# A change to a kernel

A Trainium2 kernel in raw Bass. Each change is traced through the code before it is run; then its result is given, and at the end why.

## The inputs

From the reference program:

~~~python
D_MODEL = 2048
BATCH = 1
SEQ = 256
DEPTH = 1
CHUNK = 64
Q_BLOCK = 128
SSM_WIDTH = 1024
SSM_GROUP = 16
SSM_GROUPS = SSM_WIDTH // SSM_GROUP
SSM_STATE = 64
ATTN_WIDTH = 1024
N_HEADS = 8
HEAD_DIM = ATTN_WIDTH // N_HEADS // 2
V_DIM = 2 * HEAD_DIM
IN_WIDTH = SSM_WIDTH + 3 * ATTN_WIDTH + 2 * D_MODEL
_FF_RAW = -(-8 * D_MODEL // 3)
D_FF = -(-_FF_RAW // 256) * 256
N_BUCKETS = 32
MAX_DISTANCE = 128
RMS_EPS = 1e-6
SUBLN_EPS = 1e-5
DEPTH_2 = 2
CONV_DIM = 512
CONV_K = 3
MLA_HEADS = 8
QK_NOPE = 128
QK_ROPE = 64
QK_HEAD = QK_NOPE + QK_ROPE
V_DIM_2 = 128
MLA_DIM = MLA_HEADS * V_DIM_2
Q_LORA = 512
KV_LORA = 256
ROPE_THETA = 10000.0
RWKV_HEADS = 8
RWKV_N = 64
RWKV_DIM = RWKV_HEADS * RWKV_N
DECAY_LORA = 64
A_LORA = 64
RWKV_SHIFT_SIZES = (RWKV_DIM, DECAY_LORA, RWKV_DIM, RWKV_DIM, A_LORA)
RWKV_SHIFT_DIM = 3 * RWKV_DIM + DECAY_LORA + A_LORA
RWKV_GN_EPS = 64e-5
MIX_DIM = CONV_DIM + MLA_DIM + RWKV_DIM
IN_TOTAL = sum(IN_SIZES)
LN_EPS = 1e-5
def setup_inputs(seed=0):
    out = dict(first_inputs(seed))
    for name, value in second_inputs(seed + 1).items():
        if name != "x":
            out[name + "_2"] = value
    return out
def setup_inputs(seed=0):
    import zlib
    import numpy as np
    out = dict(_drawn_inputs(seed))
    spreads = {}
    factors = {'norm1_w': 2.839,
     'lam_re': 64.0,
     'lam_im': 33.704,
     'log_step': 23.081,
     'ssm_b_re': 45.528,
     'ssm_b_im': 45.331,
     'ssm_c_re': 47.096,
     'ssm_c_im': 47.136,
     'b_glu': 8.0,
     'q_norm_w': 5.386,
     'k_norm_w': 5.582,
     'lambda_k1': 2.677,
     'lambda_k2': 4.225,
     'subln_w': 5.797,
     'norm2_w': 3.679,
     'q_norm_g_2': 8.0,
     'kv_norm_g_2': 8.0,
     'rwkv_w0_2': 3.111,
     'rwkv_w2_2': 5.172,
     'rwkv_k_k_2': 64.0,
     'rwkv_k_a_2': 5.894,
     'rwkv_gn_g_2': 46.576,
     'rwkv_gn_b_2': 48.081}
    for name, (base, spread) in spreads.items():
        noise = np.random.default_rng([zlib.crc32(name.encode()), seed]).standard_normal(out[name].shape)
        drawn = base * np.exp(spread * noise) if base else spread * noise
        out[name] = __import__('jax').numpy.asarray(drawn.astype(out[name].dtype))
    for name, factor in factors.items():
        out[name] = (out[name] * factor).astype(out[name].dtype)
    return out
~~~

## The kernel

This version passes the check below. Parts that the changes do not touch are left out, as marked.

~~~python
from contextlib import ExitStack
import numpy as np
import concourse.bass as bass
from concourse import mybir
F32 = mybir.dt.float32
F32R = mybir.dt.float32r
I32 = mybir.dt.int32
ALU = mybir.AluOpType
ACT = mybir.ActivationFunctionType
AXX = mybir.AxisListType.X
MUL, ADD, SUB, MAX = ALU.mult, ALU.add, ALU.subtract, ALU.max
T = 256
# ... lines 13 to 25 left out
MATS = ["ident", "flip", "bd", "ones", "si", "eye", "lv01", "lv23", "lv45", "causal", "rot"]
COLS = ["eps6", "eps5", "epsg", "halfpi", "sgn", "nsgn", "par0", "par1", "half0", "half1", "freq"]
NFIRST = 128 * 4 + 3 * T + len(COLS)
NCONST = NFIRST + 128 * (len(MATS) - 4)
# ... lines 30 to 52 left out
class Marks:
    def __init__(self, sem, *names):
        self.sem, self.per, self.made_so_far = sem, len(names), 0
        self.at = {n: i + 1 for i, n in enumerate(names)}
    def __call__(self, name, turn=0):
        return self.sem, self.per * turn + self.at[name]
    def made(self, name, turn=0):
        self.made_so_far += 1
        assert self.made_so_far == self.per * turn + self.at[name], (name, turn)
        return self.sem
class Job:
    def __init__(self, name, W, pieces, KT, home, tokens=False, first=0):
        self.name, self.W, self.pieces, self.KT = name, W, pieces, KT
        self.home, self.tokens, self.first = home, tokens, first
# ... lines 67 to 77 left out
    def until(self, name):
        return self.go(max(self.ends[name] - self.t, 0))
# ... lines 80 to 95 left out
def pair(x, i):
    return flat(x[:, 2 * i:2 * i + 2, :])
# ... lines 98 to 100 left out
def program(nc, A, out, ctx):
    def sem(name):
        return ctx.enter_context(nc.semaphore(name))
    def marks(name, *names):
        return Marks(sem(name), *names)
    arena = ctx.enter_context(nc.sbuf_tensor("arena", [128, ARENA], F32))
    base = nc.lookup_mloc(arena).addr
    posi = ctx.enter_context(nc.sbuf_tensor("posi", [128, T], I32))
# ... lines 109 to 111 left out
    kept = nc.dram_tensor("kept", (2, 2, 128, 2048), F32, kind="Internal").ap()
    at = [0]
# ... lines 114 to 120 left out
    class Pair:
# ... lines 122 to 125 left out
        def lo(self, a, b):
            return self.l[:, a:b]
        def hi_f(self, a, b):
            return self.h[:, a:b].bitcast(F32)
# ... lines 130 to 133 left out
    cst = alloc("cst", NCONST)
# ... lines 135 to 142 left out
    xt = v3(alloc("xt", 4096), 2)
    XX = Pair("XX", 4096)
    RAW, PARTS = 4, 3
# ... lines 146 to 152 left out
    at[0] = (ARENA - 384) // 8 * 8
# ... lines 154 to 189 left out
    at[0] = PHASE
# ... lines 191 to 200 left out
    X1, X2 = v3(alloc("X1", 1024), 8), v3(alloc("X2", 1024), 8)
# ... lines 202 to 208 left out
    at[0] = UNITS
    sets = [{k: alloc(f"u_{k}{i}", n) for k, n in (("fr", 512), ("co", 512), ("si", 512), ("zi", 1024), ("z", 1024), ("p", 1024))}
            for i in range(2)]
    at[0] = SCR
# ... lines 213 to 218 left out
    at[0] = QK
    YP = Pair("YP", 2048)
    at[0] = AFTER
# ... lines 222 to 225 left out
    at[0] = PHASE
    FF = Pair("FF", 44 * T)
    gt = [alloc(f"gt{i}", 512) for i in range(4)]
    at[0] = (ARENA - 1024) // 8 * 8
    ang, nn, cosT, sinT = alloc("ang", T), alloc("nn", T), alloc("cosT", T), alloc("sinT", T)
    at[0] = (ARENA - 1024) // 8 * 8
    csq = alloc("csq", 2 * T)
    at[0] = PHASE
    mixT = v3(flat(xt), 16)
# ... lines 235 to 244 left out
    for c in range(2):
# ... lines 246 to 248 left out
        b["AR"], b["PB"], b["PK"] = alloc(f"r_AR{c}", 1024), alloc(f"r_PB{c}", 1536), flat(mixT[:, 4 + 4 * c:8 + 4 * c, :])
# ... lines 250 to 253 left out
        b["AU"] = [pair(rx, c), pair(kx, c)]
        b["FT"], b["ST"], b["yo"], b["v"] = b["t0"], b["kk"], b["kb"], b["a"]
        RB.append(b)
    at[0] = LAYER
    MXr, MXc = Pair("MXr", 1024), Pair("MXc", 1024)
    at[0] = LOCAL
# ... lines 260 to 266 left out
    at[0] = OWN
    MXa = Pair("MXa", 2048)
    at[0] = LOCAL
    xr, lng, lnb = v3(alloc("xr", 4096), 2), alloc("lng", 2048), alloc("lnb", 2048)
    jobs = []
    def add(name, W, pieces, KT, home, **kw):
        jobs.append(Job(name, W, pieces, KT, home, **kw))
    def cols(name, n, W, c0, KT, home, **kw):
        for c in range(n):
            add(f"{name}{c}", W, [(c0 + 512 * c, 512)], KT, home, **kw)
    w1 = A["w_in"][0]
    cols("u", 2, w1, 0, 16, "AV")
    cols("q", 2, w1, 1024, 16, "AA", tokens=True)
    cols("k", 2, w1, 2048, 16, "AA", tokens=True)
    cols("v", 2, w1, 3072, 16, "AV", tokens=True)
# ... lines 282 to 286 left out
    cols("wo", 4, A["w_out"][0], 0, 16, "VV", tokens=True)
    for c in range(11):
        add(f"fg{c}", A["w_ffn_gate"][0], [(512 * c, 512)], 16, "AA")
        add(f"fu{c}", A["w_ffn_up"][0], [(512 * c, 512)], 16, "VV")
    cols("fd", 4, A["w_ffn_down"][0], 0, 44, "VV", tokens=True)
    for l in range(2):
        W, Wq, Wk = A["w_in_2"][l], A["w_uq_2"][l], A["w_ukv_2"][l]
        add(f"misc{l}", W, [(4416, 64), (5504, 64), (2816, 64), (2816, 64), (2560, 256)], 16, "VA")
        for name, c, home in (("rk", 4480, "VV"), ("rv", 4992, "VV"), ("rr", 3904, "VV"), ("cq", 2048, "AV"),
# ... lines 296 to 304 stand in the diff
            add(f"vn{c}{l}", Wk, [(256 * (4 * c + i) + 128, 128) for i in range(4)], 2, "AV", tokens=True)
        for name, c, home in (("mg1", 3392, "AA"), ("cb", 0, "VV")):
            add(f"{name}{l}", W, [(c, 512)], 16, home)
        for c in range(4):
            add(f"xo{c}{l}", A["w_out_2"][l], [(512 * c, 512)], 16, "VV", first=12, tokens=True)
    STEP, PIECE, ENDS, OF, NA, NV, na, nv, filled = [], [], {}, {}, {}, {}, 0, 0, [0] * RAW
    for i, j in enumerate(jobs):
        j.banks = (0, 1) if i % 2 == 0 else (2, 3)
        for m in range(0, j.KT, 2):
            k, p = (j.first + m) % j.KT, len(PIECE)
            filled[p % RAW] += 16 * len(j.pieces)
            PIECE.append((j, k, filled[p % RAW], m + 2 == j.KT))
            STEP += [(j, k, p, 0, m == 0), (j, k + 1, p, 1, False)]
        OF[j.name], ENDS[j.name], j.over = j, len(STEP), len(PIECE)
        j.freed = []
        for h in j.home:
            na, nv = na + (h == "A"), nv + (h == "V")
            j.freed.append((h, na if h == "A" else nv))
        NA[j.name], NV[j.name] = na, nv
    NP = len(PIECE)
    s_raw = [sem(f"s_raw{i}") for i in range(RAW)]
    s_ones, s_cst, s_pos, s_n1, s_par = sem("s_ones"), sem("s_cst"), sem("s_pos"), sem("s_n1"), sem("s_par")
# ... lines 327 to 332 stand in the diff
    EV = {"A": s_evA, "V": s_evV}
    def freed(j, i):
        h, n = OF[j].freed[i]
        return EV[h], n
# ... lines 337 to 339 left out
    def over(name):
        return s_mm, OF[name].over
    XQ, XS, XA, XD = marks("x_sq", "q"), marks("x_sum", "s"), marks("x_root", "s"), marks("x_diag", "r", "d")
    XTR, NH, NL, LY = marks("x_turn", "t"), marks("x_hi", "h"), marks("x_lo", "l"), marks("ln_y", "y")
    LNS, LNR, LX, YT = marks("ln_stat", "b"), marks("ln_mv", "m", "r"), marks("ln_x", "x"), marks("y_tok", "m", "b")
# ... lines 345 to 371 left out
    BXA, BXV, RXA, RXV = marks("c_hi", "h"), marks("c_lo", "l"), marks("r_hi", "h"), marks("r_lo", "l")
# ... lines 373 to 376 left out
    MOE, MXA, MXV = marks("mo_v", "o"), marks("mo_hi", "h"), marks("mo_lo", "l")
# ... lines 378 to 400 left out
    def _(e):
        e.dma_start(cst[:, 0:NFIRST], A["consts"][:, 0:NFIRST]).then_inc(s_ones, 16)
        for h in range(2):
            for t in range(2):
                c = slice(1024 * h, 1024 * h + 1024)
                e.dma_start(xt[:, t, c], A["x"][0, 128 * t:128 * t + 128, c]).then_inc(s_x[h], 16)
        def weights(p):
# ... lines 408 to 411 left out
            dst, o = raw[r].rearrange("p (t c) -> p t c", t=2), 0
            for c, w in j.pieces:
# ... lines 414 to 420 stand in the diff
        e.dma_start(step, A["log_step"][0].partition_broadcast(128)).then_inc(s_s5, 16)
        for d, name in ((br, "ssm_b_re"), (bi, "ssm_b_im")):
            src = A[name][0].rearrange("(n q) p c -> q p n c", q=2)
# ... lines 424 to 452 stand in the diff
                    e.dma_start(w2a2[0:64, :], A["rwkv_w2_2"][l]).then_inc(s_lora, 16)
                    e.dma_start(w2a2[64:128, :], A["rwkv_a2_2"][l]).then_inc(s_lora, 16)
            weights(p)
        for m in range(8):
            c, t = m // 2, m % 2
            e.wait_ge(*OUT("o", m))
            e.dma_start(out[0, 128 * t:128 * t + 128, 512 * c:512 * c + 512], xr[:, t, 512 * c:512 * c + 512]).then_inc(s_out, 16)
        e.wait_ge(s_out, 16 * 8)
    @blk.tensor
    def _(e):
        at, taken = Pace(ENDS), {}
        def bank(b, s, value):
            if b in taken:
                e.wait_ge(*taken[b])
            taken[b] = (s, value)
        def mm(o, lhsT, rhs, start, stop):
            return e.matmul(o, lhsT, rhs, start=start, stop=stop, skip_group_check=True)
        def operand(j, k):
# ... lines 471 to 483 left out
            elif j.name == "fd0" and k % 2 == 0:
# ... lines 485 to 491 stand in the diff
            elif n == "xo0" and k % 2 == 0:
                if k < 4:
                    e.wait_ge(*BXV("l", 2 * int(l) + k // 2))
                elif k < 12:
                    e.wait_ge(*MXV("l", 4 * int(l) + k // 2 - 2))
                else:
                    e.wait_ge(*RXV("l", 2 * int(l) + k // 2 - 6))
        def moving(j, k):
# ... lines 500 to 508 left out
            if n[:2] in ("nq", "pq"):
# ... lines 510 to 512 left out
            if n[:2] == "xo":
                return MXc.tile(k) if k < 4 else MXa.tile(k - 4) if k < 12 else MXr.tile(k - 12)
            return XX.tile(k)
        def step(t):
            j, k, p, i, first = STEP[t]
            end, w = t + 1 == ENDS[j.name], wp[p % PARTS]
            if first:
                bank(j.banks[0], *freed(j.name, 0))
                bank(j.banks[1], *freed(j.name, 1))
# ... lines 522 to 525 left out
            if j.tokens:
                for h in range(2):
                    (xh, xl), b, c = [x[:, 128 * h:128 * h + 128] for x in moving(j, k)], B[j.banks[h]], (512 * i, 512 * i + 512)
                    mm(b, xh, w.hi(*c), first, False)
                    mm(b, xh, w.lo(*c), False, False)
                    last = mm(b, xl, w.hi(*c), False, end)
            else:
                xh, xl = moving(j, k)
                for m in range(4):
# ... lines 535 to 537 left out
                    last = mm(d, w.lo(*c), xh, False, end)
            if i == 1:
                last.then_inc(s_mm, 1)
        def main(steps):
            for t in steps:
                step(t)
# ... lines 544 to 546 left out
        def turned_x(stage, g):
# ... lines 548 to 551 left out
            elif stage == 2:
                e.wait_ge(*freed(f"fd{g // 2}", 1))
            else:
                e.wait_ge(*LX("x", 2 * (g // 2) + 1))
            for k in range(2):
                for t in range(2):
                    src, o = (xr if stage == 3 else xt)[:, t, 256 * g + 128 * k:256 * g + 128 * k + 128], 256 * k + 128 * t
# ... lines 559 to 577 left out
        e.wait_ge(*ZERO("z"))
        e.transpose(B[5][:, 0:128], prow[0], ident)
# ... lines 580 to 586 stand in the diff
            main(at.share(1.95))
        main(at.until("u1"))
        def s_weights(i):
# ... lines 590 to 594 left out
            e.transpose(B[7][:, 256:384], X1[:, i, :], ident)
            e.transpose(B[7][:, 384:512], X2[:, i, :], ident).then_inc(WTR.made("t", i), 1)
        def s_result(t):
# ... lines 598 to 602 left out
            for m, (w, x, part) in enumerate(((0, "zi", 0), (1, "zi", 1), (2, "p", 1), (1, "p", 0))):
# ... lines 604 to 609 left out
        for t in range(16):
# ... lines 611 to 616 left out
            for part in range(2):
                for k in range(2):
                    rows = slice(32 * (r + k), 32 * (r + k) + 32)
# ... lines 620 to 694 left out
        def r_stage(l, c, i):
# ... lines 696 to 792 left out
            elif 9 <= i < 19:
# ... lines 794 to 801 left out
                blocks(b, X["P"], X["XT"]).then_inc(P_.made(f"xt{lev}", l), 1)
# ... lines 803 to 872 left out
        e.wait_ge(s_cst, 16)
        for l in range(2):
# ... lines 875 to 884 left out
            e.wait_ge(*CQA("k0", l))
            ones(5, csq, True, True).then_inc(CQP.made("k", l), 1)
# ... lines 887 to 893 stand in the diff
                x = pair(qp, i) if i < 2 else kpe
                bank(4 + i, *RV_("a", 3 * l + i))
                mm(B[4 + i][:, 0:256 * n], M["rot"], x, True, True).then_inc(RPE.made("r", 3 * l + i), 1)
            main(at.until(f"vn1{l}"))
            emptied(e, f"kn1{l}")
            main(at.share(2))
            for what, u in MLA_TURNS:
                for c in range(2):
                    h, k = HEADS[c][u], 8 * l + 2 * u + c
                    P, pT, _ = ME[c]
                    if what == "S":
                        b, rw = B[4 + c], slice(64 * (h % 2), 64 * (h % 2) + 64)
# ... lines 906 to 932 left out
    def _(e):
        at = Pace(ENDS)
        tt, ts, stt = e.tensor_tensor, e.tensor_scalar, e.scalar_tensor_tensor
        def lo(d, src, hi):
            return tt(d, src, hi, SUB)
        def split(p):
            r, q = slot_of(p)
            e.wait_ge(s_hi, p + 1)
            lo(wp[q].lo(0, 1024), raw[r], wp[q].hi_f(0, 1024)).then_inc(s_lo, 1)
        def evac(j):
            n, l = j.name[:-1], j.name[-1]
            b = [B[x] for x in j.banks]
            if n not in ("gs", "ga", "glu", "rg", "cg", "mg0", "mg1") and n[:2] != "fg":
                e.wait_ge(*over(j.name))
            if n in HOME:
                c, dst = int(l), HOME[n]
                e.tensor_copy(pair(dst, 2 * c + 1), b[1]).then_inc(s_evV, 1)
            elif n in ("cq", "cc", "pq"):
                e.tensor_copy(pair({"cq": cq, "cc": cu, "pq": qp}[n], 1), b[1]).then_inc(s_evV, 1)
            elif n in ("nq0", "nq1", "kn0", "kn1"):
                e.tensor_copy(pair(qn if n[0] == "n" else kn, 2 * int(n[2]) + 1), b[1]).then_inc(s_evV, 1)
# ... lines 954 to 959 left out
            elif n == "glu":
                c = int(l)
                for i in range(2):
                    m = 2 * c + i
                    e.wait_ge(s_evA, j.freed[i][1])
                    tt(sig[i], sig[i], pair(yT, m), MUL).then_inc(GV.made("g", m), 1)
                    e.wait_ge(*GA("h", m))
                    lo(XX.lo(512 * m, 512 * m + 512), sig[i], XX.hi_f(512 * m, 512 * m + 512)).then_inc(YSL.made("l", m), 1)
            elif n in ("pa", "ps"):
                c = int(l)
                g = sga[:, 4 * c:4 * c + 4, :] if n == "pa" else sgs(c)
                for i in range(2):
                    tt(pair(g, i), pair(g, i), b[i], MUL).then_inc(s_evV, 1)
                if n == "ps":
                    e.wait_ge(*MSA("h", c))
                    w = slice(1024 * c, 1024 * c + 1024)
                    lo(MM.l[:, w], flat(sgs(c)), MM.hi_f(w.start, w.stop)).then_inc(MSV.made("l", c), 1)
# ... lines 977 to 981 left out
            elif n[:2] == "fu":
# ... lines 983 to 987 left out
                for i in range(2):
                    m = 2 * c + i
                    e.wait_ge(*FSA("h", m))
                    lo(FF.lo(512 * m, 512 * m + 512), g[i], FF.hi_f(512 * m, 512 * m + 512)).then_inc(FSV.made("l", m), 1)
# ... lines 992 to 1013 left out
            elif n == "ch":
                e.wait_ge(s_evA, NA[f"cc{l}"])
                e.wait_ge(s_evV, NV[f"cc{l}"])
                for i in range(2):
                    tt(pair(cu, i), pair(cu, i), b[i], MUL).then_inc(s_evV, 1)
                for i in range(2):
                    e.wait_ge(s_evV, j.freed[i][1])
# ... lines 1021 to 1029 left out
            elif n == "cb":
                for i in range(2):
                    m = 2 * int(l) + i
                    e.wait_ge(*CG("g", m))
                    tt(pair(cy, i), pair(cy, i), b[i], MUL).then_inc(s_evV, 1)
                    e.wait_ge(*BXA("h", m))
                    lo(MXc.lo(512 * i, 512 * i + 512), pair(cy, i), MXc.hi_f(512 * i, 512 * i + 512)).then_inc(BXV.made("l", m), 1)
            elif n in ("xo0", "xo1", "xo2", "xo3"):
                c, l = int(n[2]), int(l)
                e.wait_ge(s_xr, 16 * (4 * l + c + 1))
                for i in range(2):
                    x = xr[:, i, 512 * c:512 * c + 512]
                    stt(out=x, in0=x, scalar=4.0 ** 0.25, in1=b[i], op0=MUL, op1=ADD).then_inc(s_evV, 1)
                for i in range(2):
                    m = 4 * i + c
                    e.wait_ge(s_evV, j.freed[i][1])
                    e.bn_stats(bns[:, 6 * m:6 * m + 6], xr[:, i, 512 * c:512 * c + 512]).then_inc(LNS.made("b", 8 * l + 2 * c + i), 1)
        def main(steps):
# ... lines 1048 to 1054 stand in the diff
        def norm(key, x, wkey, dst, fence=0):
            first, n, ev = NORM[key]
# ... lines 1057 to 1062 left out
            for i in range(n + 1):
# ... lines 1064 to 1070 left out
                if i:
                    m = i - 1
                    e.wait_ge(*NHI("h", first + m))
                    lo(dst.lo(512 * m, 512 * m + 512), sqr[m % 2], dst.hi_f(512 * m, 512 * m + 512)).then_inc(NLV.made("l", first + m), 1)
# ... lines 1075 to 1087 left out
        def rest_of_x(stage, g):
            n, b, w = 8 * stage + g, B[4 + g % 4], slice(512 * g, 512 * g + 512)
            e.wait_ge(*NH("h", n))
            if stage < 2:
                for k in range(2):
                    w = slice(512 * g + 256 * k, 512 * g + 256 * k + 256)
                    last = stt(out=XX.lo(w.start, w.stop), in0=b[:, 256 * k:256 * k + 256], scalar=col(("norm1", "norm2")[stage], 2 * g + k),
                               in1=XX.hi_f(w.start, w.stop), op0=MUL, op1=SUB)
            else:
                last = lo(XX.lo(w.start, w.stop), b if stage == 2 else sqr[g % 2], XX.hi_f(w.start, w.stop))
            last.then_inc(NL.made("l", n), 1)
        e.wait_ge(s_ones, 16)
        e.wait_ge(*PCP("c1"))
        e.tensor_copy(pcol[:, 0:16], B[5][:, 0:16]).then_inc(PCV.made("c1"), 1)
# ... lines 1102 to 1111 stand in the diff
        e.tensor_copy(pcol[:, 16:256], B[5][:, 16:256]).then_inc(PCV.made("c2"), 1)
        e.wait_ge(*PCV("c2"))
# ... lines 1114 to 1171 left out
        tt(fi, fi, den, MUL).then_inc(SV.made("fi"), 1)
        e.wait_ge(*SV("fi"))
# ... lines 1174 to 1180 stand in the diff
        tt(m3, m1, m2, SUB).then_inc(SV.made("re"), 1)
        e.wait_ge(*DLA("e"))
# ... lines 1183 to 1221 left out
        for t in range(16):
# ... lines 1223 to 1231 left out
            for k in range(2):
                h = slice(512 * k, 512 * k + 512)
# ... lines 1234 to 1273 left out
        def d_scores(c, u):
# ... lines 1275 to 1292 left out
            for q, w in ((0, slice(0, 128)), (1, slice(128, 384))):
# ... lines 1294 to 1296 left out
            for q, w in ((0, slice(0, 128)), (1, slice(128, 384))):
                last = stt(out=E0[:, w], in0=E0[:, w], scalar=st[:, 2 + q:3 + q], in1=E1[:, w], op0=MUL, op1=SUB)
            last.then_inc(DS.made("p", k), 1)
        for what, u in DIFF_TURNS:
            for c in range(2):
# ... lines 1302 to 1305 left out
                elif what == "N":
# ... lines 1307 to 1311 left out
                    stt(out=pair(aT, p), in0=pair(aT, p), scalar=col("subln"), in1=sd, op0=MUL, op1=MUL).then_inc(ONV.made("o", p), 1)
                if u == 3 and what != "S":
                    i = 2 * (what == "O") + c
                    e.wait_ge(*YSA("h", i))
                    lo(YP.lo(512 * i, 512 * i + 512), pair(yT, i), YP.hi_f(512 * i, 512 * i + 512)).then_inc(YSV.made("l", i), 1)
# ... lines 1317 to 1319 left out
        for i in range(4):
            e.wait_ge(*ASA("h", i))
            lo(XX.lo(2048 + 512 * i, 2560 + 512 * i), pair(aT, i), XX.hi_f(2048 + 512 * i, 2560 + 512 * i)).then_inc(ASV.made("l", i), 1)
        e.wait_ge(s_evA, NA["ga3"])
# ... lines 1324 to 1329 stand in the diff
                rest_of_x(1, g)
            if g > 1:
                main(at.go(2))
        main(at.until("fg2"))
        e.wait_ge(s_pos, 16)
        e.tensor_copy(ang, posi[:, :]).then_inc(ROV.made("c"), 1)
# ... lines 1336 to 1341 left out
        for i, c in enumerate((C1, C2, C3)):
# ... lines 1343 to 1355 left out
        def r_stage(l, c, i):
# ... lines 1357 to 1360 left out
            rc, kc, vc = pair(rx, c), pair(kx, c), pair(vx, c)
# ... lines 1362 to 1414 left out
            elif 9 <= i < 19 and i % 2 == 0:
# ... lines 1416 to 1420 left out
                e.wait_ge(*P_(f"xt{lev}", l))
                tt(X["XT"], X["XT"], b, ADD).then_inc(V_.made(f"xt{lev}", l), 1)
# ... lines 1423 to 1443 left out
            elif i == 27:
# ... lines 1445 to 1457 left out
                tt(pair(mixT, 6 + c), X["yo"], pair(rg, c), MUL).then_inc(V_.made("out", l), 1)
        e.wait_ge(s_cst, 16)
        for l in range(2):
# ... lines 1461 to 1463 left out
            e.wait_ge(s_kept, 16 * (l + 1))
# ... lines 1465 to 1470 left out
            e.wait_ge(s_evA, NA[f"cq{l}"])
            norm(f"cq{l}", cq, f"qg{l}", CQ, 6 + 3 * l)
# ... lines 1473 to 1482 stand in the diff
                d = pair(qp, i) if i < 2 else kp2
                w3 = lambda a: a.rearrange("p (n t) -> p n t", n=n)
# ... lines 1485 to 1487 left out
                tt(w3(rtmp[:, 0:256 * n]), w3(B[4 + i][:, 0:256 * n]), wide3(sinT, n, 256), MUL).then_inc(RV_.made("a", turn), 1)
                e.wait_ge(*RPO("c", turn))
# ... lines 1490 to 1495 stand in the diff
                for c in range(2):
                    h, k = HEADS[c][u], 8 * l + 2 * u + c
# ... lines 1498 to 1513 left out
                    elif what == "O" and u % 2:
# ... lines 1515 to 1518 left out
                        tt(flat(mixT[:, 3 + h:5 + h, :]), B[6 + c], flat(mg[:, h - 1:h + 1, :]), MUL).then_inc(MOE.made("o", m), 1)
                        e.wait_ge(*MXA("h", m))
                        n = 256 * (h - 1)
                        lo(MXa.lo(n, n + 512), pair(mixT, 2 + h // 2), MXa.hi_f(n, n + 512)).then_inc(MXV.made("l", m), 1)
# ... lines 1523 to 1533 left out
            if l == 0:
                at.limit("mg01")
                for g in range(10):
                    c = (g + 1) // 2
                    if g < 8 and (g == 0 or g % 2):
                        for t in range(2):
# ... lines 1540 to 1545 stand in the diff
                        main(at.go(2))
        for m in range(8):
            c, t = m // 2, m % 2
            w = slice(512 * c, 512 * c + 512)
            x = xr[:, t, w]
            e.wait_ge(s_gb, 16 * 16)
            stt(out=x, in0=x, scalar=mv[:, 2 * t:2 * t + 1], in1=lng[:, w], op0=SUB, op1=MUL).then_inc(OA.made("a", m), 1)
            e.wait_ge(*OA("a", m))
            stt(out=x, in0=x, scalar=rs[:, 4 + t:5 + t], in1=lnb[:, w], op0=MUL, op1=ADD).then_inc(OUT.made("o", m), 1)
    @blk.scalar
    def _(e):
        at = Pace(ENDS)
# ... lines 1558 to 1561 left out
        def split(p):
            r, q = slot_of(p)
            e.wait_ge(s_raw[r], PIECE[p][2])
            if p >= PARTS:
                e.wait_ge(s_mm, p - PARTS + 1)
            hi(wp[q].hi(0, 1024), raw[r]).then_inc(s_hi, 1)
# ... lines 1568 to 1572 left out
        def roots(stage):
            e.wait_ge(*XS("s", stage))
            act(rs[:, 2:4], rs[:, 0:2], ACT.Sqrt, bias=K["eps6"], scale=1.0 / 2048).then_inc(XA.made("s", stage), 1)
        def rounded_x(stage, g):
            n, b, w = 8 * stage + g, B[4 + g % 4], slice(512 * g, 512 * g + 512)
# ... lines 1578 to 1594 left out
        def evac(j):
            n, l = j.name[:-1], j.name[-1]
            b = [B[x] for x in j.banks]
            if n not in ("pa", "ps", "wo", "fd", "rk", "rv", "rr", "ch", "cb") and n[:2] not in ("fu", "xo"):
                e.wait_ge(*over(j.name))
            if n in HOME:
                act(pair(HOME[n], 2 * int(l)), b[0], ACT.Copy).then_inc(s_evA, 1)
            elif n in ("cq", "cc", "pq"):
                act(pair({"cq": cq, "cc": cu, "pq": qp}[n], 0), b[0], ACT.Copy).then_inc(s_evA, 1)
            elif n in ("nq0", "nq1", "kn0", "kn1"):
                act(pair(qn if n[0] == "n" else kn, 2 * int(n[2])), b[0], ACT.Copy).then_inc(s_evA, 1)
# ... lines 1606 to 1626 left out
            elif n in ("rg", "mg0", "mg1"):
                for i in range(2):
                    act(pair(rg, i) if n == "rg" else pair(mg, 2 * int(n[2]) + i), b[i], ACT.Silu).then_inc(s_evA, 1)
            elif n == "cg":
                e.wait_ge(*CH("c", 4 * int(l) + 3))
                for i in range(2):
                    act(pair(cu, i), b[i], ACT.Silu).then_inc(s_evA, 1)
# ... lines 1634 to 1647 left out
            elif n == "wo":
                c = int(l)
                for i in range(2):
                    e.wait_ge(s_evV, j.freed[i][1])
# ... lines 1652 to 1658 left out
            elif n[:2] == "fu":
                c = int(j.name[2:])
                for i in range(2):
                    m = 2 * c + i
                    e.wait_ge(s_evV, j.freed[i][1])
# ... lines 1664 to 1668 left out
            elif n == "cb":
                for i in range(2):
                    e.wait_ge(s_evV, j.freed[i][1])
                    hi(MXc.hi(512 * i, 512 * i + 512), pair(cy, i)).then_inc(BXA.made("h", 2 * int(l) + i), 1)
        def main(steps):
            for t in steps:
                j, _, p, i, _ = STEP[t]
                if i:
                    if p + 3 < NP:
                        split(p + 3)
                    if t + 1 == ENDS[j.name]:
                        evac(j)
        def root(b, D, eps, ev):
            act(rsd[:, 0:256], B[b][:, 0:256], ACT.Sqrt, bias=eps, scale=1.0 / D).then_inc(RSA.made("s", ev), 1)
# ... lines 1683 to 1699 left out
        e.preload_act_table(ACT.Sqrt)
        at.limit("gs2")
        for h in range(2):
            for t in range(2):
                e.wait_ge(s_x[h], 32)
                for q in range(2):
                    w = slice(1024 * h + 512 * q, 1024 * h + 512 * q + 512)
                    squares(0, 4 * t + 2 * h + q, 4 * h + 2 * t + q, xt[:, t, w])
        e.wait_ge(s_ones, 16)
# ... lines 1709 to 1722 stand in the diff
            last = act(dt[rows, :], by_parity[rows, q, :], ACT.Exp)
        last.then_inc(SA.made("dt"), 1)
# ... lines 1725 to 1765 left out
        for t in range(16):
# ... lines 1767 to 1773 left out
            if t == 12:
                e.wait_ge(*DA("q", 7))
                act(qkn, qkn, ACT.Sqrt, bias=K["eps6"], scale=1.0 / 64).then_inc(DQ.made("s"), 1)
# ... lines 1777 to 1796 left out
        for what, u in DIFF_TURNS:
            for c in range(2):
# ... lines 1799 to 1806 left out
                elif what == "O":
                    e.wait_ge(*OVP("o", k))
                    act(pair(aT, p), B[6 + c], ACT.Copy).then_inc(OE.made("o", p), 1)
                else:
                    p = 2 * u + c
                    e.wait_ge(*ONP("n", p))
                    act(nrm[c][1], B[4 + c], ACT.Sqrt, bias=K["eps5"], scale=1.0 / 128).then_inc(OSD.made("s", p), 1)
                if u == 3 and what != "S":
                    i = 2 * (what == "O") + c
                    e.wait_ge(*GEL("g"))
                    hi(YP.hi(512 * i, 512 * i + 512), pair(yT, i)).then_inc(YSA.made("h", i), 1)
                main(at.share(2.9))
        main(at.go(10))
        main(at.until("ga3"))
        for i in range(4):
# ... lines 1822 to 1827 stand in the diff
        for g in range(10):
            if g < 8:
# ... lines 1830 to 1845 left out
        def r_stage(l, c, i):
            X, a, b = RB[c], B[4 + 2 * c], B[5 + 2 * c]
            P_, V_, A_, G_ = RT[c], RV[c], RA[c], RG[c]
            if i == 0:
                for key, z, s, bias in (("l1", a, "sg", "w0"), ("l2", b, "a", "a0")):
                    e.wait_ge(*P_(key, l))
                    for j in range(2):
                        w = slice(256 * j, 256 * j + 256)
                        last = act(X[s][:, w], z[:, w], ACT.Sigmoid, bias=col(f"{bias}{l}", 2 * c + j))
                    last.then_inc(A_.made(s, l), 1)
            elif i == 1:
                e.wait_ge(*P_("kk", l))
                act(X["rn"], a[:, 0:8], ACT.Sqrt).then_inc(A_.made("n", l), 1)
# ... lines 1859 to 1892 left out
            elif i == 26:
                e.wait_ge(*P_("var", l))
                act(X["rv"], b[:, 0:8], ACT.Sqrt, bias=K["epsg"], scale=1.0 / 64).then_inc(A_.made("sd", l), 1)
            elif i == 27:
                main(at.until(f"rg{l}"))
        for l in range(2):
            at.limit(f"mg0{l}")
            main(at.until(f"rr{l}"))
            for c, i, w in rwkv_turns():
                if c == 0 and i == 0:
                    e.wait_ge(s_kept, 16 * (l + 1))
                r_stage(l, c, i)
                if c and i == 24:
                    e.wait_ge(*freed(f"cq{l}", 1))
                    e.wait_ge(*ROA("cos"))
                    act(sqr[0], pair(cq, 0), ACT.Square).then_inc(CQA.made("q0", l), 1)
                    act(sqr[1], pair(cq, 1), ACT.Square).then_inc(CQA.made("q1", l), 1)
# ... lines 1910 to 1919 left out
            main(at.until(f"kn1{l}"))
            for i in range(2):
                hi(MXr.hi(512 * i, 512 * i + 512), pair(mixT, 6 + i)).then_inc(RXA.made("h", 2 * l + i), 1)
# ... lines 1923 to 1925 left out
            for what, u in MLA_TURNS:
                for c in range(2):
# ... lines 1928 to 1938 left out
                    elif u % 2:
# ... lines 1940 to 1942 left out
                        e.wait_ge(*over(f"vn1{l}"))
                        hi(MXa.hi(n, n + 512), pair(mixT, 2 + h // 2)).then_inc(MXA.made("h", m), 1)
# ... lines 1945 to 1950 stand in the diff
            if l == 0:
                at.limit("mg01")
# ... lines 1953 to 1958 left out
    def _(e):
        at = Pace(ENDS)
        tt = e.tensor_tensor
        def main(steps):
            for t in steps:
                j = STEP[t][0]
                if t + 1 < ENDS[j.name]:
                    continue
                n, l = j.name[:-1], j.name[-1]
                if n == "ps":
                    c = int(l)
                    for i in range(2):
                        m = 2 * c + i
                        e.wait_ge(s_evV, j.freed[i][1])
                        tt(pair(sgs(c), i), pair(sgs(c), i), pair(sga, m), ADD).then_inc(GSP.made("a", m), 1)
                elif n == "cg":
                    for i in range(2):
                        e.wait_ge(s_evA, j.freed[i][1])
                        tt(pair(cy, i), pair(cy, i), pair(cu, i), MUL).then_inc(CG.made("g", 2 * int(l) + i), 1)
# ... lines 1978 to 1981 left out
            e.dma_start(d, src).then_inc(s_par, 16)
        e.dma_start(tb[0:8, 0:32], A["rel_bias"].rearrange("b h -> h b"), allow_slow_non_contiguous=True).then_inc(s_at, 16)
# ... lines 1984 to 1990 stand in the diff
            last = e.tensor_scalar(X2[:, :, w], X2[:, :, w], K[f"par{q}"], -1.0, MUL, MUL)
        last.then_inc(SSP.made("x"), 1)
# ... lines 1993 to 2003 left out
        for what, u in DIFF_TURNS:
            for c in range(2):
                p = 2 * (u // 2) + c
                if what == "O":
# ... lines 2008 to 2010 left out
                    tt(nrm[c][0], pair(aT, p), pair(aT, p), MUL).then_inc(OQ.made("q", p), 1)
# ... lines 2012 to 2014 left out
        at.limit("wo3")
# ... lines 2016 to 2021 stand in the diff
            AR = n8(X["AR"])
# ... lines 2023 to 2061 left out
        e.wait_ge(s_cst, 16)
        for l in range(2):
# ... lines 2064 to 2075 left out
            emptied(e, f"pq{l}")
            for i in range(3):
                n, turn = 2 if i < 2 else 1, 3 * l + i
                x, d = (pair(qp, i), pair(qp, i)) if i < 2 else (kpe, kp2)
# ... lines 2080 to 2084 left out
            for what, u in MLA_TURNS:
                for c in range(2):
                    if what == "O" and u % 2:
# ... lines 2088 to 2093 stand in the diff
                at.limit("mg01")
                e.wait_ge(*NL("l", 31))
                e.wait_ge(s_gb, 16 * 8)
                for m in range(8):
                    c, t = m // 2, m % 2
                    w = slice(512 * c, 512 * c + 512)
# ... lines 2100 to 2105 stand in the diff
       "positions_2", "w_in_2", "conv_w_2", "q_norm_g_2", "w_uq_2", "kv_norm_g_2", "w_ukv_2", "rwkv_mu_2",
       "rwkv_w0_2", "rwkv_w2_2", "rwkv_a0_2", "rwkv_a2_2", "rwkv_k_k_2", "rwkv_k_a_2", "rwkv_r_k_2", "rwkv_gn_g_2",
       "rwkv_gn_b_2", "w_out_2", "ln_g_2", "ln_b_2"]
def kernel(**inputs):
# ... lines 2110 to 2112 left out
    arrays, aps = {"consts": constants()}, {}
# ... lines 2114 to 2121 left out
~~~

## The check

Each version is built for the chip and then run in the instruction-level simulator with its race detector on. The run must end, and the outputs must be finite and agree with the reference within bounds. A version can fail by a data race, a semaphore race, a deadlock, NaN or inf, wrong values, a read of memory that it has not written, or a refusal by the build. The simulator fills memory that was never written with NaN and refuses most reads of bytes that still belong to an earlier tile.

## Change 1, to the kernel above

~~~diff
--- before.py
+++ after.py
@@ -296,9 +296,9 @@
                               ("rg", 5568, "AA"), ("cc", 512, "AV"), ("ch", 1024, "VV"), ("cg", 1536, "AA"),
                               ("mg0", 2880, "AA")):
             add(f"{name}{l}", W, [(c, 512)], 16, home)
+        add(f"pq{l}", Wq, [(192 * i + 128, 64) for i in range(8)], 4, "AV")
         for c in range(2):
             add(f"nq{c}{l}", Wq, [(192 * (4 * c + i), 128) for i in range(4)], 4, "AV")
-        add(f"pq{l}", Wq, [(192 * i + 128, 64) for i in range(8)], 4, "AV")
         for c in range(2):
             add(f"kn{c}{l}", Wk, [(256 * (4 * c + i), 128) for i in range(4)], 2, "AV")
         for c in range(2):
@@ -327,6 +327,7 @@
     s_x = [sem("s_x0"), sem("s_x1")]
     s_s5, s_at, s_tp, s_hb, s_lora, s_out = (sem("s_s5"), sem("s_at"), sem("s_tp"), sem("s_hb"), sem("s_lora"),
                                              sem("s_out"))
+    s_c5 = sem("s_c5")
     s_kept, s_xr, s_gb = sem("s_kept"), sem("s_xr"), sem("s_gb")
     s_hi, s_lo, s_mm = sem("s_hi"), sem("s_lo"), sem("s_mm")
     s_evA, s_evV, s_fence = sem("s_evA"), sem("s_evV"), sem("s_fence")
@@ -414,7 +415,7 @@
                 src = j.W[128 * k:128 * k + 256, c:c + w].rearrange("(t p) c -> p t c", p=128)
                 e.dma_start(dst[:, :, o:o + w], src).then_inc(s_raw[r], 16)
                 o += w
-        for p in range(3):
+        for p in range(4):
             weights(p)
         for i, name in enumerate(("lam_re", "lam_im")):
             e.dma_start(lam[i][0:32, :], A[name][0].rearrange("(n q) p -> n (q p)", q=2)).then_inc(s_s5, 16)
@@ -424,29 +425,14 @@
             for q in range(2):
                 e.dma_start(d[64 * q:64 * q + 64, :].rearrange("p (n c) -> p n c", n=32), src[q]).then_inc(s_s5, 16)
         cv = lambda n: A[n][0].rearrange("g c p -> (g c) p").rearrange("(i q) p -> q i p", q=128)
-        for d, name in ((X1, "ssm_c_re"), (X2, "ssm_c_im")):
-            for q in range(2):
-                e.dma_start(d[:, :, 64 * q:64 * q + 64], cv(name)).then_inc(s_s5, 16)
-        e.dma_start(posi[:, :], A["positions_2"][0].partition_broadcast(128)).then_inc(s_pos, 16)
-        e.dma_start(cst[:, NFIRST:NCONST], A["consts"][:, NFIRST:NCONST]).then_inc(s_cst, 16)
-        tokens = lambda a: a.rearrange("t p c -> p t c")
-        first_of = lambda name: OF[name].over - OF[name].KT // 2
-        for p in range(3, NP):
-            for l, (name, s, value) in enumerate((("misc0", *freed("fd3", 1)), ("rk1", *YT("b", 7)))):
-                if p == OF[name].over:
-                    e.wait_ge(s, value)
-                    e.dma_start(tokens(kept[l]), xt).then_inc(s_kept, 16)
-            for l in range(2):
-                for c in range(4):
-                    w = slice(512 * c, 512 * c + 512)
-                    if p == first_of(f"xo{c}{l}") + 4:
-                        if c == 0:
-                            e.wait_ge(s_kept, 16 * (l + 1))
-                            e.wait_ge(*MXV("l", 4 * l + 3))
-                        e.dma_start(xr[:, :, w], tokens(kept[l])[:, :, w]).then_inc(s_xr, 16)
-                    elif p == first_of(f"xo{c}{l}") + 6:
-                        e.dma_start(lng[:, w], A["ln_g_2"][l, w].partition_broadcast(128)).then_inc(s_gb, 16)
-                        e.dma_start(lnb[:, w], A["ln_b_2"][l, w].partition_broadcast(128)).then_inc(s_gb, 16)
+        for p in range(4, NP):
+            if p == 6:
+                for d, name in ((X1, "ssm_c_re"), (X2, "ssm_c_im")):
+                    for q in range(2):
+                        e.dma_start(d[:, :, 64 * q:64 * q + 64], cv(name)).then_inc(s_c5, 16)
+            elif p == 8:
+                e.dma_start(posi[:, :], A["positions_2"][0].partition_broadcast(128)).then_inc(s_pos, 16)
+                e.dma_start(cst[:, NFIRST:NCONST], A["consts"][:, NFIRST:NCONST]).then_inc(s_cst, 16)
             for l, name in enumerate(("fd3", "xo30")):
                 if p == OF[name].over + 3:
                     e.wait_ge(*over(name))
@@ -485,7 +471,7 @@
                 e.wait_ge(*FSV("l", k // 2))
             elif n == "misc" and k % 2 == 0:
                 e.wait_ge(*NL("l", 16 + 8 * int(l) + k // 2))
-            elif n == "nq0" and k % 2 == 0:
+            elif n == "pq" and k % 2 == 0:
                 e.wait_ge(*normed(f"cq{l}", k // 2))
             elif n == "kn0" and k % 2 == 0:
                 e.wait_ge(*normed(f"ck{l}", k // 2))
@@ -580,7 +566,7 @@
         e.transpose(B[5][:, 128:256], prow[1], ident).then_inc(PCP.made("c2"), 1)
         main(at.share(1.95 * 4))
         bank(5, *SV("li"))
-        e.wait_ge(s_s5, 16 * 11)
+        e.wait_ge(s_s5, 16 * 7)
         e.transpose(B[5][:, 0:32], lam[0][0:32, :], ident[0:32, 0:32])
         e.transpose(B[5][:, 32:64], lam[1][0:32, :], ident[0:32, 0:32]).then_inc(SLT.made("lam"), 1)
         for _ in range(5):
@@ -887,7 +873,7 @@
             main(at.until(f"cg{l}"))
             main(at.go(6))
             at.limit(f"cb{l}")
-            main(at.until(f"kn1{l}"))
+            main(at.until(f"nq0{l}"))
             emptied(e, f"pq{l}")
             for i in range(3):
                 n = 2 if i < 2 else 1
@@ -1048,7 +1034,7 @@
             for t in steps:
                 j, _, p, i, _ = STEP[t]
                 if i:
-                    if p + 3 < NP:
+                    if p + 3 < NP and not (t + 1 == ENDS[j.name] and j.name in ("wo3", "xo30")):
                         split(p + 3)
                     if t + 1 == ENDS[j.name]:
                         evac(j)
@@ -1102,10 +1088,10 @@
         roots(0)
         e.wait_ge(*PCV("c1"))
         for g in range(10):
+            if g < 3:
+                split(g)
             if g < 8:
                 rest_of_x(0, g)
-            if g < 3:
-                split(g)
             if g > 1:
                 main(at.go(2))
         e.wait_ge(*PCP("c2"))
@@ -1174,7 +1160,7 @@
         b3 = lambda a: a.rearrange("p (n c) -> p n c", n=32)
         wide = lambda a: a.unsqueeze(2).broadcast_to([128, 32, 16])
         main(at.share(1.95))
-        e.wait_ge(s_s5, 16 * 11)
+        e.wait_ge(s_s5, 16 * 7)
         tt(b3(m1), b3(br), wide(fr), MUL)
         tt(b3(m2), b3(bi), wide(fi), MUL).then_inc(SV.made("re2"), 1)
         e.wait_ge(*SV("re2"))
@@ -1324,6 +1310,7 @@
         at.limit("wo3")
         main(at.until("wo3"))
         at.limit("fd3")
+        split(OF["wo3"].over + 2)
         roots(1)
         for g in range(10):
             if g < 8:
@@ -1473,10 +1460,7 @@
             main(at.go(2))
             norm(f"ck{l}", ckv, f"kvg{l}", CK)
             at.limit(f"cb{l}")
-            main(at.until(f"kn1{l}"))
-            for i in range(2):
-                e.wait_ge(*RXA("h", 2 * l + i))
-                lo(MXr.lo(512 * i, 512 * i + 512), pair(mixT, 6 + i), MXr.hi_f(512 * i, 512 * i + 512)).then_inc(RXV.made("l", 2 * l + i), 1)
+            main(at.until(f"nq0{l}"))
             e.wait_ge(*ROA("cos"))
             for i in range(3):
                 n, turn = 2 if i < 2 else 1, 3 * l + i
@@ -1490,6 +1474,9 @@
                 e.wait_ge(*RV_("a", turn))
                 tt(d, d, rtmp[:, 0:256 * n], ADD).then_inc(RV_.made("d", turn), 1)
             main(at.until(f"vn1{l}"))
+            for i in range(2):
+                e.wait_ge(*RXA("h", 2 * l + i))
+                lo(MXr.lo(512 * i, 512 * i + 512), pair(mixT, 6 + i), MXr.hi_f(512 * i, 512 * i + 512)).then_inc(RXV.made("l", 2 * l + i), 1)
             main(at.share(2))
             sc = 192.0 ** -0.5
             for what, u in MLA_TURNS:
@@ -1540,6 +1527,8 @@
                             if c < 4:
                                 x = xr[:, t, 512 * c:512 * c + 512]
                                 ts(x, x, mv[:, 2 * t:2 * t + 1], rs[:, 4 + t:5 + t], SUB, MUL).then_inc(LX.made("x", 2 * c + t), 1)
+                    if g == 1:
+                        split(OF["xo30"].over + 2)
                     if 1 <= g < 9:
                         rest_of_x(3, g - 1)
                     if g > 1:
@@ -1709,14 +1698,14 @@
         roots(0)
         e.wait_ge(*PCV("c1"))
         for g in range(10):
+            if g < 3:
+                split(g)
             if g < 8:
                 rounded_x(0, g)
-            if g < 3:
-                split(g)
             if g > 1:
                 main(at.go(2))
         main(at.share(1.95 * 4))
-        e.wait_ge(s_s5, 16 * 11)
+        e.wait_ge(s_s5, 16 * 7)
         by_parity = step.rearrange("p (n q) -> p q n", q=2)
         for q in range(2):
             rows = slice(64 * q, 64 * q + 64)
@@ -1822,6 +1811,8 @@
             e.wait_ge(*ONV("o", i))
             hi(XX.hi(2048 + 512 * i, 2560 + 512 * i), pair(aT, i)).then_inc(ASA.made("h", i), 1)
         at.limit("wo3")
+        main(at.until("wo2"))
+        e.preload_act_table(ACT.Sqrt)
         main(at.until("wo3"))
         at.limit("fd3")
         roots(1)
@@ -1945,6 +1936,8 @@
                     main(at.share(1.2))
             main(at.until(f"cb{l}"))
             at.limit(f"xo3{l}")
+            main(at.until(f"xo2{l}"))
+            e.preload_act_table(ACT.Sqrt)
             main(at.until(f"xo3{l}"))
             e.wait_ge(*LNR("m", l))
             act(rs[:, 4:6], v3(mv[:, 0:4], 2)[:, :, 1], ACT.Sqrt, bias=K["eps5"], scale=1.0).then_inc(LNA.made("s", l), 1)
@@ -1984,7 +1977,7 @@
         for i, name in enumerate(("lambda_q1", "lambda_k1", "lambda_q2", "lambda_k2")):
             e.dma_start(lamv[:, i, :], A[name][0].partition_broadcast(128)).then_inc(s_at, 16)
         at.limit("gs2")
-        e.wait_ge(s_s5, 16 * 11)
+        e.wait_ge(s_c5, 16 * 4)
         for q in range(2):
             w = slice(64 * q, 64 * q + 64)
             e.tensor_scalar(X1[:, :, w], X1[:, :, w], K[f"par{q}"], None, MUL)
@@ -2016,6 +2009,9 @@
         main(at.until("wo3"))
         at.limit("fd3")
         main(at.until("fd3"))
+        tokens = lambda a: a.rearrange("t p c -> p t c")
+        e.wait_ge(*freed("fd3", 1))
+        e.dma_start(tokens(kept[0]), xt).then_inc(s_kept, 16)
         def r_stage(l, c, i):
             X = RB[c]
             P_, V_, A_, G_ = RT[c], RV[c], RA[c], RG[c]
@@ -2088,6 +2084,15 @@
                         main(at.until(f"mg{HEADS[c][u] // 4}{l}"))
                     main(at.share(1.2))
             main(at.until(f"cb{l}"))
+            e.wait_ge(s_kept, 16 * (l + 1))
+            e.wait_ge(*MXV("l", 4 * l + 3))
+            for c in range(4):
+                w = slice(512 * c, 512 * c + 512)
+                if c:
+                    e.wait_ge(*over(f"xo{c - 1}{l}"))
+                e.dma_start(xr[:, :, w], tokens(kept[l])[:, :, w]).then_inc(s_xr, 16)
+                e.dma_start(lng[:, w], A["ln_g_2"][l, w].partition_broadcast(128)).then_inc(s_gb, 16)
+                e.dma_start(lnb[:, w], A["ln_b_2"][l, w].partition_broadcast(128)).then_inc(s_gb, 16)
             at.limit(f"xo3{l}")
             main(at.until(f"xo3{l}"))
             if l == 0:
@@ -2100,6 +2105,8 @@
                     tt(xt[:, t, w], xr[:, t, w], lng[:, w], MUL).then_inc(YT.made("m", m), 1)
                     e.wait_ge(*YT("m", m))
                     tt(xt[:, t, w], xt[:, t, w], lnb[:, w], ADD).then_inc(YT.made("b", m), 1)
+                e.wait_ge(*YT("b", 7))
+                e.dma_start(tokens(kept[1]), xt).then_inc(s_kept, 16)
 INS = ["x", "norm1_w", "w_in", "lam_re", "lam_im", "log_step", "ssm_b_re", "ssm_b_im", "ssm_c_re", "ssm_c_im", "ssm_d",
        "w_glu", "b_glu", "q_norm_w", "k_norm_w", "lambda_q1", "lambda_k1", "lambda_q2", "lambda_k2", "subln_w",
        "w_proj_ssm", "w_proj_attn", "w_out", "rel_bias", "norm2_w", "w_ffn_gate", "w_ffn_up", "w_ffn_down",
~~~

### Trace

**1. Hunks in order.**
- Jobs: `pq{l}` moves ahead of `nq0`, `nq1`; banks (0,1)/(2,3) and the NA/NV counts shift.
- New semaphore `s_c5`.
- Sync queue: four weight pieces up front. The `X1`/`X2` loads move to p==6 on `s_c5`; `posi` and the second part of `cst` move to p==8. The `kept`, `xr`, `lng`, `lnb` DMAs leave this queue.
- TensorE: the CQ wait moves from `nq0` to `pq`; `s_s5` is 16*7; rope follows `nq0` instead of `kn1`.
- VectorE: the split at the last piece of `wo3` and `xo30` is skipped and done later; the first three splits precede `rest_of_x`; `s_s5` is 16*7; rope follows `nq0`; the RXV block follows `vn1`.
- ScalarE: first splits earlier; `s_s5` 16*7; two Sqrt preloads.
- GpSimd: waits `s_c5` 16*4 and now issues the `kept`, `xr`, `lng`, `lnb` DMAs.

**2. Counts of `s_s5` and `s_c5`.** `step` gives 1, `lam` 2, `br`/`bi` 2*2 = 4: seven DMAs, 112 = 16*7. `X1`/`X2` give 2*2 = 4 on `s_c5`, and 16*4 asks for all of them. Each wait needs the full sum, so no subset of completions can meet it early. The scaled columns of `X1`/`X2` are touched by GpSimd after `s_c5`. The wait in `s_weights` before its transposes is left out, but the printed scaling still publishes `SSP.made("x")`.

**3. Can GpSimd hang on the later loads?** p==6 comes after `weights(4)` and `weights(5)`. With RAW = 4 these can reuse slots 0 and 1 only after splits 0 and 1; the wait itself is left out. Those splits are at g = 0 and 1, which need ScalarE's split and stage-0 norm work. Nothing printed there waits on `SSP`. p==8 needs slots through piece 7, so splits 0..3; split 3 on ScalarE needs `s_mm >= 1`, the first piece multiplied. `s_pos` is first waited after `fg2` and `s_cst` before layer 2. Closed.

**4. Earlier first splits.** For p<3, ScalarE's split waits only on `s_raw[r]`; VectorE waits `s_hi, p + 1`. Both engines call split(0), (1), (2) in order, before x work of the same g. The raw loads do not depend on x work. `weights(3)` uses slot 3 for the first time. Closed.

**5. Deferred splits.** At the end of `wo3`, p = over-1, so the skipped call is split(over+2). VectorE later calls `split(OF["wo3"].over + 2)`: same piece, before any further main call, so `s_lo` keeps its order. ScalarE still produces that hi half at the end of its `wo3`, on `s_mm >= over`. For `xo30` the call is at g==1, while `main(at.go(2))` starts at g==2. Could TensorE be short of a piece? Pieces over and over+1 are already split; misc1 needs over+2 only after several steps, and the x turns that VectorE waits for need none of it. Sync's weights(over+3) needs slot over-1 released, already done. No cycle.

**6. `pq` first.** `pq0` gives n = "pq", so k = 0 and 2 wait on `normed(cq, 0)` and `(cq, 1)`. KT = 4, so both halves of CQ are covered, and `nq0`, `nq1` follow on the same TensorE stream. Bank release uses `freed`, computed from the new list. All compute engines read the same STEP.

Is rope before `nq1` blocked? TensorE ends `nq0`, then `emptied(e, pq)`. VectorE's `main(at.until(nq0))` includes `pq`'s evacuation, and so does ScalarE's main to `kn1`. ScalarE may then sit within `nq1`, while TensorE is in rope. Rope needs RPE from TensorE, RPO from GpSimd, "a" from VectorE and `ROA("cos")`, made earlier. GpSimd too waits only for `pq`. VectorE then runs to `vn1`. No printed line makes rope depend on ScalarE passing `nq1`.

**7. Memory of the moved rope and RXV.** Rope changes `qp`, `kp2` and uses `rtmp`, while `qn` and `kn` may now be written beside it. In the old order `qn` and `kn` were live during rope, so they cannot share bytes with it. The layout lines 235-266 that would show other aliases are left out. RXV still waits `RXA("h", 2l+i)`; ScalarE makes it after `kn1`, and VectorE reaches `vn1` without needing RXV. `xo0` waits RXV later. Closed on the printed lines.

**8. `kept` DMAs.** `kept[0]` is written after `freed("fd3", 1)`, the last VectorE increment of a "VV" job, hence after the last residual write of `xt`. `kept[1]` is written after `YT("b", 7)`, an explicit wait, so GpSimd's own unfinished adds do not matter. Can the two increments on `s_kept` mix? In layer 0 GpSimd waits `s_kept, 16` before the `xr` loads, and only later issues `kept[1]`. VectorE and ScalarE wait 16*(l+1) before `mixT`, which shares `xt`. Source and destination are both F32, so the software queue takes them.

**9. `xr`, `lng`, `lnb` loads.** Order is `s_kept`, `MXV("l", 4l+3)`, c = 0, then `over(xo0)`, c = 1, and so on to `over(xo2)`, c = 3. Deadlock? xo2 needs xo0's banks; xo0's evacuation needs `s_xr` 16(4l+1), whose DMA has gone. xo3 needs xo1's evacuation, whose DMA follows `over(xo0)`. xo2 ending releases c = 3. No cycle, and GpSimd's CG work is issued earlier, in main to `cg`.

Do these loads overwrite live LOCAL bytes? c = 0 waits for the last attention product. Formerly `lng` at c = 0 came six pieces into `xo0`, but that position required only split(first+2), which VectorE did before evacuating `cb`; so `cb` was not covered then either. For c >= 1, `over(xo0)` implies BXV, MXV and RXV, all awaited as operands.

**10. `s_xr` with partial waits.** VectorE waits 16, 32, ... while DMA c=1 can start with c=0 still in flight. The Trainium skill's DMA page warns that two DMAs in flight on one semaphore may fill an early count. Was it stricter before? Old c=1 went at first_of(xo1)+4, gated only by raw slots, with split(first_of(xo0)+7) or so done, which precedes VectorE's evacuation of xo0. So the old loads overlapped the same way, on one queue, with the same values. The queue changes from sync to GpSimd, and `lng`/`lnb` loads sit between. This is a real weakness on hardware; that the check flags it newly is not shown. `s_gb` is waited at 128 and 256, full sums; the second set starts only after `MXV("l", 7)`, beyond layer 0's norm.

**11. Table preloads.** Between `wo2` and `wo3`, and `xo2` and `xo3`, they write no tensor. `at.limit` is set first and the until calls increase.

**12. Weighing.** No broken count, cycle or unordered access follows from the printed lines. The riskiest new accesses are the `xr` loads from GpSimd. Their memory order closes on `e.wait_ge(*MXV("l", 4 * l + 3))` and `e.wait_ge(*over(f"xo{c - 1}{l}"))`; the remaining doubt is the shared `s_xr`, then unseen aliases around rope. A pass is forecast.

Verdict before the run: it passes the check (chance of passing: 80 in 100).

### Result

The version failed with a semaphore race.

~~~text
SemaphoreRace: DVE (I-23552) waits for semaphore $119 s_xr >= 16, which can be met by Pool (I-27966) (incremented it to 16) and also by Pool (I-27970) (incremented it to 32): on hardware the wait may pass after either.
~~~

## Trying a fix

Step 10 found this fault. DVE's `s_xr >= 16` guards `xo00`; Pool I-27966 and I-27970 are likely its c = 0 and c = 1 `xr` loads. `over(xo0)` orders neither DVE's wait nor the first completion before c = 1; GpSimd must wait for that completion. c = 2 and 3 need it too.

~~~diff
--- before.py
+++ after.py
@@ -2091,4 +2091,5 @@
                 if c:
                     e.wait_ge(*over(f"xo{c - 1}{l}"))
+                    e.wait_ge(s_xr, 16 * (4 * l + c))
                 e.dma_start(xr[:, :, w], tokens(kept[l])[:, :, w]).then_inc(s_xr, 16)
                 e.dma_start(lng[:, w], A["ln_g_2"][l, w].partition_broadcast(128)).then_inc(s_gb, 16)
~~~

Each later `xr` load in a layer starts after the preceding load's full count of 16, so its increment follows those DVE counted. Layer 1's c = 0 load follows layer 0's waits through `NL("l", 31)`. The added wait needs only loads already issued, so it adds no cycle. `s_gb` is waited at full sums and `s_kept` is ordered. The remaining risk is a hidden alias under the earlier `lng` and `lnb` loads or around rope. Chance of passing: 77 in 100.

The patched version passed the check.

The pass confirms that ordering each later `xr` load after the preceding one's completion removes the race; the patched version was not run on a chip. It cures the fault, and gives up the overlap of successive `xr` loads within a layer. "GpSimd must wait for that completion" is too strong: a Pool wait on VectorE's evacuation, or a semaphore per column, would also close it. No other place needs mending in the printed lines.

## Why change 1 failed

An increment that a wait for at least a count did not count is safe if it is ordered after the wait, or after the increments that the wait counted. That is settled from the tools' source. The Trainium skill's DMA page gives the chip's side: engines finish independently, so two DMAs on one semaphore can reach an early count together. A chip can be harmed. What protected the sync queue's loads is not settled by the printed lines.

The trace in hindsight. Step 10 found the place and dismissed it. It cited the skill's warning, then closed with "the old loads overlapped the same way" and "that the check flags it newly is not shown". The passing kernel's verdict was taken as proof for a changed issuer and order. The printed test was direct: does any Pool wait before the second load follow VectorE's first wait, or the first load's completion? For the second load `over(f"xo{c - 1}{l}")` does neither: the matmuls of `xo0` wait neither for anything that VectorE issues after its first wait nor for the first load's completion. The patched version adds the second kind.

Nor was "overlapped the same way" shown. On the old sync queue, weight pieces first+4 to first+7 of `xo0` were issued after the first load. If a slot is reused only after its split, `split` had waited on `s_raw` for those pieces before the second load was issued. Pool had no such wait on anything queued behind its first load. Whether this kept the old version clean rests on left-out lines and the tool's rules.

Step 9 used the `over` wait rightly for memory order, but its old count was one too high: if a slot is reused after `RAW` = 4 pieces, `weights(first+5)` needs split(first+1), not split(first+2). Its conclusion is unaffected. Step 12's "No broken count, cycle or unordered access follows from the printed lines" is false for the count of `s_xr`: the printed lines leave the c = 1 increment ordered after neither VectorE's first wait nor the increments which that wait counts. Step 12 weighed the shared `s_xr` as a remaining doubt, yet forecast a pass; that doubt decided the case.

To carry over. When DMAs that share a counting semaphore move to another queue, check for each partial wait that the next DMA is issued only after that wait has passed or after the counted DMAs have completed; a wait on matmuls that themselves follow neither gives neither, while a wait for the preceding load's count, or one semaphore per load in flight, closes it.
